# A change to a kernel

A Trainium2 kernel in Tile. Each change is traced through the code before it is run; then its result is given, and at the end why.

## The inputs

From the reference program:

~~~python
D_MODEL = 2048
BATCH = 1
SEQ = 512
DEPTH = 1
HEAD_DIM = 128
N_HEADS = D_MODEL // HEAD_DIM
N_HEADS_A = N_HEADS // 2
N_HEADS_B = N_HEADS - N_HEADS_A
WIDTH_A = N_HEADS_A * HEAD_DIM
WIDTH_B = N_HEADS_B * HEAD_DIM
DIL_CONFIGS = ((128, 1), (512, 4), (2048, 16))
DIL_BLOCK = 128
NSA_KV_GROUPS = 2
NSA_HPG = N_HEADS_B // NSA_KV_GROUPS
KV_WIDTH_B = NSA_KV_GROUPS * HEAD_DIM
CMP_BLOCK = 32
CMP_STRIDE = 16
CMP_HIDDEN = 2 * HEAD_DIM
SEL_BLOCK = 64
SEL_TOP_N = 16
SEL_FORCED_LOCAL = 2
SEL_Q_CHUNK = 64
FORCE_BONUS = 1.0e3
WIN_SIZE = 512
WIN_BLOCK = 128
N_GATES = 3
FFN_HIDDEN = -(-(8 * D_MODEL) // (3 * 256)) * 256
RMS_EPS = 1e-6
NEG_INF = -1e30
COL_SIZES = (WIDTH_A, WIDTH_A, WIDTH_A,
             WIDTH_B,
             KV_WIDTH_B, KV_WIDTH_B,
             KV_WIDTH_B, KV_WIDTH_B,
             KV_WIDTH_B, KV_WIDTH_B,
             N_HEADS_B * N_GATES)
P_IN = sum(COL_SIZES)
kernel_name = "hybrid_dilated_nsa_swiglu_block"
def setup_inputs(seed: int = 0) -> dict:
    key = jax.random.key(seed)
    ks = jax.random.split(key, 20)
    f32 = jnp.float32
    nrm = lambda k, shape, fan_in: jax.random.normal(k, shape, f32) * (fan_in ** -0.5)
    gain = lambda k, shape: 1.0 + 0.02 * jax.random.normal(k, shape, f32)
    return {
        "x": jax.random.normal(ks[0], (BATCH, SEQ, D_MODEL), f32),
        "norm1_g": gain(ks[1], (DEPTH, D_MODEL)),
        "w_in": nrm(ks[2], (DEPTH, D_MODEL, P_IN), D_MODEL),
        "cmp_pe_k": 0.1 * jax.random.normal(ks[3], (DEPTH, CMP_BLOCK, HEAD_DIM), f32),
        "cmp_w1_k": nrm(ks[4], (DEPTH, CMP_BLOCK * HEAD_DIM, CMP_HIDDEN), CMP_BLOCK * HEAD_DIM),
        "cmp_w2_k": nrm(ks[5], (DEPTH, CMP_HIDDEN, HEAD_DIM), CMP_HIDDEN),
        "cmp_pe_v": 0.1 * jax.random.normal(ks[6], (DEPTH, CMP_BLOCK, HEAD_DIM), f32),
        "cmp_w1_v": nrm(ks[7], (DEPTH, CMP_BLOCK * HEAD_DIM, CMP_HIDDEN), CMP_BLOCK * HEAD_DIM),
        "cmp_w2_v": nrm(ks[8], (DEPTH, CMP_HIDDEN, HEAD_DIM), CMP_HIDDEN),
        "grp_norm_a": gain(ks[9], (DEPTH, WIDTH_A)),
        "grp_norm_b": gain(ks[10], (DEPTH, WIDTH_B)),
        "w_out": nrm(ks[11], (DEPTH, WIDTH_A + WIDTH_B, D_MODEL), WIDTH_A + WIDTH_B),
        "norm2_g": gain(ks[12], (DEPTH, D_MODEL)),
        "w_gate": nrm(ks[13], (DEPTH, D_MODEL, FFN_HIDDEN), D_MODEL),
        "w_up": nrm(ks[14], (DEPTH, D_MODEL, FFN_HIDDEN), D_MODEL),
        "w_down": nrm(ks[15], (DEPTH, FFN_HIDDEN, D_MODEL), FFN_HIDDEN),
        "final_g": gain(ks[16], (D_MODEL,)),
    }
def setup_inputs(seed=0):
    import zlib
    import numpy as np
    out = dict(_drawn_inputs(seed))
    spreads = {}
    factors = {'norm1_g': 2.71,
     'cmp_pe_k': 8.0,
     'grp_norm_a': 15.389,
     'grp_norm_b': 15.802,
     'norm2_g': 5.2,
     'final_g': 8.433,
     'cmp_pe_v': 3.109}
    for name, (base, spread) in spreads.items():
        noise = np.random.default_rng([zlib.crc32(name.encode()), seed]).standard_normal(out[name].shape)
        drawn = base * np.exp(spread * noise) if base else spread * noise
        out[name] = __import__('jax').numpy.asarray(drawn.astype(out[name].dtype))
    for name, factor in factors.items():
        out[name] = (out[name] * factor).astype(out[name].dtype)
    return out
~~~

## The kernel

This version passes the check below. Parts that the changes do not touch are left out, as marked.

~~~python
import math
from collections import deque
from contextlib import ExitStack
import numpy as np
import concourse.bass as bass
import concourse.tile as tile
from concourse import mybir
from concourse._compat import with_exitstack
F32 = mybir.dt.float32
F32R = mybir.dt.float32r
AF = mybir.ActivationFunctionType
OP = mybir.AluOpType
S = 512
D = 2048
KB = D // 128
HD = 128
NH = 8
FF = 5632
FB = FF // 128
PH = 4
NPH = FB // PH
PASS2 = tuple(8 * b + a for a in range(8) for b in range(2))
EPS = 1e-6
BIG = 1e30
TWO = 1
AHEAD = (1, 2)
CLOSE = (1, 2, 3, 4)
OFF_QA, OFF_KA, OFF_VA, OFF_QB = 0, 1024, 2048, 3072
OFF_KC, OFF_VC, OFF_KS, OFF_VS, OFF_KW, OFF_VW, OFF_G = 4096, 4352, 4608, 4864, 5120, 5376, 5632
SM_G1, SM_G2, SM_GF, SM_GA, SM_GB, SM_PK, SM_PV = 0, 16, 32, 48, 56, 64, 96
NSM = 128
NCMP = 31
MH, ML, WH, WL = 32, 32, 16, 16
W1_AFTER = {"ks": (0, 0), "kw": (3, 3), "vs": (3, 3), "vw": (2, 2)}
def plan():
    p = [("c", u) for u in range(8)]
    n = 0
    for name in ("ks", "kw", "vs", "vw"):
        for half in range(2):
            p.append(("in", name, 0, half))
            for _ in range(W1_AFTER[name][half]):
                p.append(("w1", n))
                n += 1
    for j in range(NH):
        if j == 4:
            for name in ("ks", "kw", "vs", "vw"):
                for half in range(2):
                    p.append(("in", name, 1, half))
        for name in ("qb", "qa", "ka", "va"):
            for half in range(2):
                p.append(("in", name, j, half))
    for half in (1, 0):
        p += [("out", nb, half) for nb in (range(KB) if half else PASS2)]
    p += [("quad", f, q) for f in range(FB) for q in range(4)]
    return p
IN_OFF = {"ks": OFF_KS, "kw": OFF_KW, "vs": OFF_VS, "vw": OFF_VW, "qb": OFF_QB, "qa": OFF_QA,
          "ka": OFF_KA, "va": OFF_VA}
@with_exitstack
def block_kernel(ctx: ExitStack, tc: tile.TileContext, xt, wst, wdn, smalls, wg, w2c, bias, ident_in, out):
    nc = tc.nc
    ctx.enter_context(tc.manual_schedule())
    units = plan()
    pe, act, dve, pool_e, sp = nc.tensor, nc.scalar, nc.vector, nc.gpsimd, nc.sync
    base = ctx.enter_context(tc.tile_pool(name="base", bufs=1))
    wp = ctx.enter_context(tc.tile_pool(name="wp", bufs=1))
    ps = ctx.enter_context(tc.tile_pool(name="ps", bufs=1, space=bass.MemoryType.PSUM))
    def placed(pool, n, at, **kw):
        return pool.tile([128, n + 64], F32R, **kw)[:, at:at + n]
    sm = base.tile([128, NSM], F32, name="sm")
    ident = base.tile([128, 128], F32, name="ident")
    ones = base.tile([128, 128], F32, name="ones")
    slot = {x: base.tile([128, KB * S + 64], F32R, name="a" + x) for x in "hl"}
    ah = slot["h"][:, MH:MH + KB * S].rearrange("p (a b) -> p a b", b=S)
    al = slot["l"][:, ML:ML + KB * S].rearrange("p (a b) -> p a b", b=S)
    dve.memset(ones, 1.0)
    act.activation(ident[:, :1], ones[:, :1], AF.Copy)
    warm = ps.tile([128, 512], F32, tag="misc", name="warm")
    for _ in range(12):
        pe.matmul(warm[:, :128], ones, ones, start=True, stop=True)
    raws = {}
    state = {"dma": 0, "split": 0}
    LA = 4
    def load_to(n):
        while state["dma"] < min(n, len(units)):
            u = state["dma"]
            t = wp.tile([128, 1024], F32, tag="raw", name="raw", bufs=LA)
            for k in range(2 if u < TWO else 1):
                c = slice(512 * k, 512 * k + 512) if u < TWO else slice(0, 1024)
                sp.dma_start(t[:, c], wst[u][:, c])
            raws[u] = t
            state["dma"] += 1
    late = {}
    jobs = []
    todo_b = deque()
    lag = deque()
    def wsplit(even):
        return (placed(wp, 512, MH if even else WH, tag="wh", name="wh", bufs=5),
                placed(wp, 512, ML if even else WL, tag="wl", name="wl", bufs=5))
    class Job:
        def __init__(self, src, prep=None, post=None, load=None, dst=None, even=False):
            self.src, self.prep, self.post, self.load, self.dst, self.even = src, prep, post, load, dst, even
        def first(self):
            if self.load:
                self.load()
            if self.prep:
                self.prep()
            self.h, self.l = self.dst() if self.dst else wsplit(self.even)
            act.activation(self.h, self.src(), AF.Copy)
        def second(self):
            dve.tensor_tensor(self.l, self.src(), self.h.bitcast(F32), op=OP.subtract)
            if self.post:
                self.post()
    def half_of(u, k):
        return lambda: raws[u][:, 512 * k:512 * k + 512]
    for u, d in enumerate(units):
        if d[0] != "quad":
            for k in range(2):
                jobs.append(Job(half_of(u, k), load=lambda u=u: load_to(u + 1), even=True))
    n_plain = len(jobs)
    total = n_plain + 14 * FB + KB * NPH
    def split_to(n):
        while state["split"] < min(n + 1, len(jobs)):
            i = state["split"]
            jobs[i].first()
            if i:
                jobs[i - 1].second()
            state["split"] += 1
            if state["split"] == total:
                jobs[i].second()
    def mm3(o, wh, wl, mh, ml, start, stop):
        pe.matmul(o, wh, mh, start=start, stop=False)
        pe.matmul(o, wh, ml, start=False, stop=False)
        pe.matmul(o, wl, mh, start=False, stop=stop)
    pos = {"half": 0}
    side_hook = [lambda: None]
    def next_half():
        i = pos["half"]
        pos["half"] += 1
        split_to(i + (AHEAD[i] if i < len(AHEAD) else 3 if i < len(jobs) - KB - 1 else 4))
        if i < n_plain:
            load_to(i // 2 + LA)
        while lag and lag[0][0] <= i:
            lag.popleft()[1]()
        j = jobs[i]
        return j.h, j.l
    def later(n, f):
        i = len(lag)
        while i and lag[i - 1][0] > pos["half"] + n:
            i -= 1
        lag.insert(i, (pos["half"] + n, f))
    def flush():
        while lag:
            lag.popleft()[1]()
    def run_unit(subs):
        for k in range(0, len(subs), 4):
            h, l = next_half()
            for s in range(4):
                o, mh, ml, st, sp_ = subs[k + s]
                mm3(o, h[:, 128 * s:128 * s + 128], l[:, 128 * s:128 * s + 128], mh, ml, st, sp_)
                if s % 2:
                    side_hook[0]()
    class Rsqrt:
        def __init__(self, cols, width, eps=None):
            nt = len(cols)
            p = ps.tile([128, 512], F32, tag="misc", name="prs")
# ... lines 166 to 168 left out
            rs = base.tile([128, 8, 8], F32, tag="rs", name="rs", bufs=2)
# ... lines 170 to 179 left out
        def invert(self):
            dve.tensor_tensor(self.z, self.v, self.y, op=OP.mult)
            dve.tensor_scalar(self.v, self.v, EPS, None, op0=OP.mult)
    class Spread:
        def __init__(self, col):
            self.n = col.shape[-1]
            self.r = base.tile([128, 512], F32, tag="r", name="r", bufs=1)
            for t in range(self.n):
                dve.tensor_scalar(self.r[:, 128 * t:128 * t + 128], ident, col[:, t:t + 1], None, op0=OP.mult)
        def __call__(self, copy=True, tag="misc", bufs=1):
            pb = ps.tile([128, 512], F32, tag=tag, name="prb", bufs=bufs)
            for t in range(self.n):
                c = slice(128 * t, 128 * t + 128)
                pe.matmul(pb[:, c], ones, self.r[:, c], start=True, stop=True)
            if not copy:
                return pb
            act.activation(self.r[:, :128 * self.n], pb[:, :128 * self.n], AF.Copy)
            return self.r
    def tokens(*accs):
        return [[a[:, 128 * t:128 * t + 128] for a in accs] for t in range(accs[0].shape[-1] // 128)]
    def split_act(i, src, gain):
        act.activation(ah[:, i, :], src, AF.Copy, scale=gain)
        dve.scalar_tensor_tensor(al[:, i, :], src, gain, ah[:, i, :].bitcast(F32), op0=OP.mult,
                                 op1=OP.subtract)
    attn = ExitStack()
    ap_ = attn.enter_context(tc.tile_pool(name="attn", bufs=1))
    osb = ap_.tile([128, KB, S], F32, name="osb")
    gates = ap_.tile([128, 4, 32], F32, name="gates")[:, :, :24]
    kc = ap_.tile([128, 64], F32, name="kc")
    acc = ap_.tile([128, 2, S], F32, name="acc")
    cmp_ = ExitStack()
    cp = cmp_.enter_context(tc.tile_pool(name="cmp", bufs=1))
    kvs = cp.tile([128, 2, 2, 16, 2, 2, 32], F32R, name="kvs")
    wgt = cp.tile([128, KB, 24], F32, name="wgt")
    wgs = cp.tile([128, KB, 2, 24], F32R, name="wgs")
    w2 = osb[:, 0, :].rearrange("p (a b) -> p a b", a=4)
    hids = osb[:, 1, :].rearrange("p (s h) -> p s h", s=2)
    hidt = [osb[:, 2, :128].rearrange("p (a r b) -> p a r b", a=2, r=1),
            osb[:, 3, :384].rearrange("p (a g r b) -> p a g r b", a=2, g=2, r=3)]
    def tmp(name="tmp"):
        return ap_.tile([128, S], F32, tag="tmp", name=name, bufs=3)
    sp.dma_start(sm, smalls)
    xc = {}
    def load_x(k):
        t = tmp("xc")
        sp.dma_start(t, xt[k])
        xc[k] = t
# ... lines 227 to 229 left out
    pc = [ps.tile([128, 512], F32, tag=t, name="pc", bufs=2) for t in ("proj", "proj", "sc", "sc")]
    def square(k, x):
        t = acc[:, 0, :] if k == 0 else cp.tile([128, S], F32, tag="ku", name="xsq", bufs=2)
        act.activation(t, x, AF.Square)
        if k:
            dve.tensor_tensor(acc[:, 0, :], acc[:, 0, :], t, op=OP.add)
    for k in range(KB):
        x = xc.pop(k)
        split_act(k, x, sm[:, SM_G1 + k:SM_G1 + k + 1])
        later(0 if k < KB - 1 else -1, lambda k=k, x=x: square(k, x))
        if k + 2 < KB:
            load_x(k + 2)
# ... lines 242 to 251 left out
    pg = ps.tile([128, 512], F32, tag="o", name="pg")
# ... lines 253 to 259 left out
    def kv_low():
        if pend:
            l, u, h = pend.pop()
            dve.tensor_tensor(l, u, h.bitcast(F32), op=OP.subtract)
    def kv_part(s, g, v):
# ... lines 265 to 269 left out
        u = cp.tile([128, S], F32, tag="ku", name="ku", bufs=2)
        uv = u.rearrange("p (i c) -> p i c", i=16)
        n = 32 - v
        if v:
            pool_e.memset(uv[:, :, 31:], 0.0)
        dve.tensor_tensor(uv[:, :, :n], tv[:, :, v:], sm[:, c:c + 16, None].to_broadcast([128, 16, n]), op=OP.add)
        h, l = (kvs[:, s, v, :, i, g, :] for i in range(2))
        act.activation(h, uv, AF.Copy)
# ... lines 278 to 284 left out
    def task():
        (tasks.popleft() if tasks else kv_low)()
    side_hook[0] = task
    def gates_out():
        t = tmp()
        dve.tensor_tensor(t[:48, :], pg[:48, :], r1[:48, :], op=OP.mult)
        p = ps.tile([128, 4, 128], F32, tag="misc", name="pgt")
        for b in range(4):
            pe.transpose(p[:, b, :48], t[:48, 128 * b:128 * b + 128], ident[:48, :48])
        act.activation(gates, p[:, :, :24], AF.Copy)
        dve.tensor_tensor(gates, gates, p[:, :, 24:48], op=OP.add)
        act.activation(gates, gates, AF.Sigmoid)
    hid = {}
    def w1_unit(n):
        s, i = divmod(n, 8)
        if n == 0:
            hid[0] = ps.tile([128, 512], F32, tag="t", name="phid", bufs=2)
            hid[1] = ps.tile([128, 512], F32, tag="t", name="phid", bufs=2)
# ... lines 303 to 314 left out
    def compressed(s):
        pt = ps.tile([128, 512], F32, tag="misc", name="phidt")
# ... lines 317 to 330 left out
        p2 = ps.tile([128, 512], F32, tag="misc", name="pcmp")
# ... lines 332 to 344 left out
    def in_unit(p, half):
        run_unit([(p, ah[:, 8 * half + k, :], al[:, 8 * half + k, :], half == 0 and k == 0,
                   half == 1 and k == 7) for k in range(8)])
    def kvq(tag):
        return ap_ if tag[1] in "sw" else late["pool"]
    def evac(p, tag, scale=None, keep=False):
        t = tmp()
        if scale is None:
            dve.tensor_tensor(t, p, r1, op=OP.mult)
        else:
            dve.scalar_tensor_tensor(t, p, scale, r1, op0=OP.mult, op1=OP.mult)
        ph, pl = (MH, ML) if tag[0] == "k" else (WH, WL)
        h = placed(kvq(tag), S, ph, tag=tag + "h", name=tag + "h")
        l = placed(kvq(tag), S, pl, tag=tag + "l", name=tag + "l")
        act.activation(h, t, AF.Copy)
        dve.tensor_tensor(l, t, h.bitcast(F32), op=OP.subtract)
        return (h, l, t) if keep else (h, l)
    def evac_v(p):
        t = tmp()
        dve.tensor_tensor(t, p, r1, op=OP.mult)
        return t
    def v_turn(t, tag):
        p = ps.tile([128, 512], F32, tag="misc", name="pv")
        for b in range(4):
            pe.transpose(p[:, 128 * b:128 * b + 128], t[:, 128 * b:128 * b + 128], ident)
        h = placed(kvq(tag), S, WH, tag=tag + "h", name=tag + "h")
        l = placed(kvq(tag), S, WL, tag=tag + "l", name=tag + "l")
        act.activation(h, p, AF.Copy)
        dve.tensor_tensor(l, p, h.bitcast(F32), op=OP.subtract)
        return (h, l)
    SCALE = -1.0 / math.sqrt(HD)
    def load_bias(i):
        b = late["pool"].tile([128, 640], F32, tag="bias", name="bias", bufs=2)
        sp.dma_start(b, bias[i])
        return b
    class Att:
        def __init__(self, kind, q, k, v, bias_t, gate, o, first, last, done=None):
            self.kind, self.q, self.k, self.v, self.bias = kind, q, k, v, bias_t
            self.gate, self.o, self.first, self.last, self.done = gate, o, first, last, done
            self.e = {}
            self.s_steps = [self.cmp_s] if kind == "cmp" else [lambda: self.s([3]), lambda: self.s([2]),
                                                               lambda: self.s([1, 0])]
            self.t_steps = [self.cmp_t, self.cmp_pv] if kind == "cmp" else [
                lambda: self.t([3]), lambda: self.t([2]), lambda: self.t([1, 0]), self.pv]
        def scale_rows(self, e, den, t, guard):
            if guard:
                dve.tensor_scalar(den, den, 1e-30, None, op0=OP.max)
            dve.reciprocal(den, den)
            if self.gate is None:
                dve.tensor_scalar(e, e, den, None, op0=OP.mult)
            else:
                dve.tensor_scalar(e, e, den, gates[:, t, self.gate:self.gate + 1], op0=OP.mult, op1=OP.mult)
        def s(self, tiles):
            p = ps.tile([128, 512], F32, tag="sc", name="psc", bufs=2)
            e = late["pool"].tile([128, 128 * sum(t + 1 for t in tiles)], F32, tag=f"e{tiles[0]}", name="e")
            st = late["pool"].tile([128, 4], F32, tag="st", name="st", bufs=4)
# ... lines 401 to 421 left out
        def t(self, tiles):
            p = ps.tile([128, 512], F32, tag="t", name="pt", bufs=2)
# ... lines 424 to 437 left out
        def pv(self):
            vh, vl = self.v()
            if self.first:
                self.o["p"] = ps.tile([128, 512], F32, tag="o", name="po")
            p = self.o["p"]
            for b in range(4):
                q0 = min(b, 2)
                n = 4 - q0
                mh = et_h[:, 3 * b + q0:3 * b + 4, :]
                ml = et_l[:, 3 * b + q0:3 * b + 4, :]
                mm3(p[:, 128 * q0:512], vh[:, 128 * b:128 * b + 128], vl[:, 128 * b:128 * b + 128], mh, ml,
                    self.first and b == 0, self.last and b == 3)
            if self.last:
                self.done(p)
        def cmp_s(self):
            p = ps.tile([128, 512], F32, tag="sc", name="psc", bufs=2)
            e = late["pool"].tile([128, 4, 32], F32, tag="ec", name="ec")
            e3 = late["e3"]
            st = late["pool"].tile([128, 16], F32, tag="stc", name="stc", bufs=2)
            q = self.q[2]
            for t in range(4):
                pe.matmul(p[:, 32 * t:32 * t + 32], q[:, 128 * t:128 * t + 128], self.k, start=True, stop=True)
            for t in range(4):
                dve.tensor_tensor_reduce(e[:, t, :NCMP], p[:, 32 * t:32 * t + NCMP],
                                         self.bias[:, 512 + 32 * t:512 + 32 * t + NCMP], 1.0, 1e29, OP.add,
                                         OP.min, st[:, t:t + 1])
                act.activation(e[:, t, :NCMP], e[:, t, :NCMP], AF.Exp, bias=st[:, t:t + 1], scale=-1.0,
                               accum_out=st[:, 4 + t:5 + t])
            dve.tensor_scalar(st[:, 4:8], st[:, 4:8], 1e-30, None, op0=OP.max)
            dve.reciprocal(st[:, 4:8], st[:, 4:8])
            for t in range(4):
                dve.tensor_scalar(e3[:, t, :, :NCMP], e[:, t, None, :NCMP].to_broadcast([128, 3, NCMP]),
                                  st[:, 4 + t:5 + t], gates[:, t, self.gate:self.gate + 1],
                                  op0=OP.mult, op1=OP.mult)
        def cmp_t(self):
            p = ps.tile([128, 512], F32, tag="t", name="pt", bufs=2)
            for t in range(4):
                pe.transpose(p[:96, 128 * t:128 * t + 128], late["e3"][:, t, :, :], ident)
            src = p.rearrange("p (b q) -> p b q", q=128)
            act.activation(et_h[:96, 0:4, :], src[:96], AF.Copy)
            dve.tensor_tensor(et_h[64:96, 0:4, :], src[64:96], et_h[64:96, 0:4, :].bitcast(F32), op=OP.subtract)
        def cmp_pv(self):
            self.o["p"] = ps.tile([128, 512], F32, tag="o", name="po")
            pe.matmul(self.o["p"], self.v(), et_h[:96, 0:4, :], start=True, stop=False)
    queue = deque()
    now = [0]
    cur = {"s": None, "t": None, "ready": deque(), "turn": 0}
    SLACK = 2
    def step():
        now[0] += 1
        for _ in range(2):
            turn = cur["turn"]
            cur["turn"] ^= 1
            if turn == 0:
                if cur["t"] is None and cur["ready"] and cur["ready"][0][0] + SLACK < now[0]:
                    cur["t"] = cur["ready"].popleft()[1]
                    cur["ti"] = 0
                    cur["tat"] = -9
                a = cur["t"]
                if a is not None:
                    is_pv = cur["ti"] == len(a.t_steps) - 1
                    if is_pv and (cur["tat"] + SLACK > now[0] or (a.v is not None and not a.v.ready())):
                        continue
                    a.t_steps[cur["ti"]]()
                    cur["tat"] = now[0]
                    cur["ti"] += 1
                    if cur["ti"] == len(a.t_steps):
                        cur["t"] = None
                    return True
            else:
                if cur["s"] is None and queue and len(cur["ready"]) == 0:
                    if isinstance(queue[0], Att):
                        cur["s"] = queue.popleft()
                        cur["si"] = 0
                    else:
                        queue.popleft()()
                        return True
                a = cur["s"]
                if a is not None:
                    t = cur["t"]
                    if t is not None and t.kind != "cmp" and a.kind != "cmp" and cur["ti"] <= cur["si"]:
                        continue
                    a.s_steps[cur["si"]]()
                    cur["si"] += 1
                    if cur["si"] == len(a.s_steps):
                        cur["s"] = None
                        cur["ready"].append((now[0], a))
                    return True
        return False
    def idle():
        return not queue and cur["s"] is None and cur["t"] is None and not cur["ready"]
    class V:
        def __init__(self, x=None):
            self.x = x
        def ready(self):
            return self.x is not None
        def __call__(self):
            return self.x
    first_acc = {0: True, 1: True}
    def head_done(i, grp):
        def f(p):
            act.activation(osb[:, i, :], p, AF.Copy)
            a = acc[:, grp, :]
            if first_acc[grp]:
                act.activation(a, p, AF.Square)
                first_acc[grp] = False
            else:
                t = tmp("osq")
                act.activation(t, p, AF.Square)
                pool_e.tensor_tensor(a, a, t, op=OP.add)
        return f
    def proj_block(upto=None):
        return ps.tile([128, 512], F32, tag="proj", name="pp", bufs=2)
    kv = {}
    n1 = 0
    def kv_group(g, w1):
        nonlocal n1
        for name in ("ks", "kw", "vs", "vw"):
            p = proj_block()
            for half in range(2):
                in_unit(p, half)
                if w1:
                    if name == "ks" and half == 0:
                        gates_out()
                    if W1_AFTER[name][half]:
                        while tasks or pend:
                            task()
                    for _ in range(W1_AFTER[name][half]):
                        w1_unit(n1)
                        n1 += 1
                        if n1 in (10, 12):
                            next(comp[0], None)
            if name[0] == "k":
                kv[name] = evac(p, name)
            else:
                kv[name] = V()
                t = evac_v(p)
                queue.append(lambda t=t, name=name, v=kv[name]: setattr(v, "x", v_turn(t, name)))
    kv_group(0, True)
    cmp_.close()
    late["pool"] = attn.enter_context(tc.tile_pool(name="attn2", bufs=1))
    et_h = placed(late["pool"], 13 * 128, MH, name="et_h").rearrange("p (a b) -> p a b", b=128)
    et_l = placed(late["pool"], 13 * 128, ML, name="et_l").rearrange("p (a b) -> p a b", b=128)
    late["e3"] = late["pool"].tile([128, 4, 3, 32], F32, name="ecs")
    dve.memset(late["e3"], 0.0)
    dve.memset(et_h[:, 11, :].bitcast(F32), 0.0)
    dve.memset(et_l[:, 11, :].bitcast(F32), 0.0)
    for _ in range(2):
        queue.appendleft(lambda: next(comp[1], None))
    side_hook[0] = step
    for j in range(NH):
        if j == 4:
            kv_group(1, False)
        g = j // 4
        bb = load_bias(8 + j)
        ba = load_bias(j)
        p = proj_block()
        for half in range(2):
            in_unit(p, half)
        q = evac(p, "qb", SCALE, True)
        o = {}
        queue.append(Att("cmp", q, kc[:, 32 * g:32 * g + 32],
                         V(et_h[:96, 7 + 3 * g, :]), bb, 3 * j, o, True, False))
        queue.append(Att("sel", q, kv["ks"], kv["vs"], bb, 3 * j + 1, o, False, False))
        queue.append(Att("win", q, kv["kw"], kv["vw"], bb, 3 * j + 2, o, False, True, head_done(8 + j, 1)))
        p = proj_block()
        for half in range(2):
            in_unit(p, half)
        q = evac(p, "qa", SCALE)
        p = proj_block()
        for half in range(2):
            in_unit(p, half)
        k = evac(p, "ka")
        v = V()
        queue.append(Att("dil", q, k, v, ba, None, {}, True, True, head_done(j, 0)))
        p = proj_block()
        for half in range(2):
            in_unit(p, half)
            if j == NH - 1 and half == 0:
                for i in range(8):
                    later(i // 2, lambda i=i: split_act(i, osb[:, 8 + i, :], sm[:, SM_GB + i:SM_GB + i + 1]))
        t = evac_v(p)
        queue.append(lambda t=t, v=v: setattr(v, "x", v_turn(t, "va")))
    base_u = units.index(("quad", 0, 0))
    dn_loads = deque((p, nb) for p in range(NPH - 1) for nb in range(KB))
    dn = {}
    def load_dn():
        if dn_loads:
            k = dn_loads.popleft()
            dn[k] = wp.tile([128, 512], F32, tag="rawd", name="rawd", bufs=2)
            sp.dma_start(dn[k], wdn[k[0], k[1]])
    fin = []
    def load_fin(n):
        while len(fin) < min(n, KB // 2):
            k = 2 * len(fin)
            fin.append(wp.tile([128, 1024], F32, tag="raw", name="fin", bufs=LA))
            sp.dma_start(fin[-1].rearrange("p (n c) -> p n c", n=2), wdn[NPH - 1, k:k + 2].rearrange("n p c -> p n c"))
    def quad_jobs(f, order):
        u = base_u + 4 * f
        def q(i, k):
            return raws[u + i][:, 512 * k:512 * k + 512]
        def comb(o, a, b, op):
            return lambda: dve.tensor_tensor(o(), a(), b(), op=op)
        def nxt(i):
            return lambda: load_to(u + 4 + i + 1)
        r = {}
        for k in range(2):
            A11, A21, A22, A12 = (lambda i=i, k=k: q(i, k) for i in range(4))
            if f == 0:
                def s1(A11=A11, A21=A21, A22=A22):
                    comb(A11, A11, A21, OP.subtract)()
                    comb(A21, A21, A22, OP.add)()
                r["P1", k] = Job(A11, load=nxt(-1))
                r["P5", k] = Job(A21, prep=s1)
                r["P7", k] = Job(A11)
                r["P4", k] = Job(A22)
            else:
                r["P1", k] = Job(A11)
                r["P7", k] = Job(A11, prep=comb(A11, A11, A21, OP.subtract))
                r["P4", k] = Job(A22, post=comb(A21, A21, A22, OP.add))
                r["P5", k] = Job(A21)
            r["P6", k] = Job(A22, prep=comb(A22, A22, A11, OP.subtract))
            r["P2", k] = Job(A12)
            r["P3", k] = Job(A12, prep=comb(A12, A12, A22, OP.subtract))
        if f + 1 < FB:
            if f == 0:
                r["P6", 1].post = nxt(1)
                r["P3", 1].post = nxt(3)
            else:
                r["P6", 1].post = nxt(0)
                r["P5", 1].post = nxt(1)
                r["P3", 1].post = nxt(3)
        else:
            r["P6", 1].post = lambda: load_fin(1)
            r["P5", 1].post = lambda: load_fin(2)
            r["P3", 1].post = lambda: load_fin(LA)
        r["P1", 0].even = f in (1, 2) or f % 8 == 5
        return [r[p, k] for p in order for k in range(2)]
    ORDER0 = ("P1", "P5", "P2", "P7", "P4", "P6", "P3")
    ORDER = ("P1", "P7", "P4", "P6", "P5", "P2", "P3")
    def dn_job(p, nb):
        return Job(lambda: dn[p, nb], post=load_dn)
    def kept(nb):
        def f():
            t, n = ("", nb) if nb < 8 else ("B11" if nb < 12 else "T1", nb % 4)
            return tuple(slot[t + x][:, at + 512 * n:at + 512 * n + 512] for x, at in (("h", WH), ("l", WL)))
        return f
    sched = []
    for f in range(FB):
        qj = quad_jobs(f, ORDER if f else ORDER0)
        p = f // PH - 1
        nb = 0
        for i, name in enumerate(ORDER if f else ORDER0):
            sched.append(("q", f, name))
            jobs += qj[2 * i:2 * i + 2]
            if f and f % PH == 0 and i:
                for _ in range(3 if i < 5 else 4):
                    if nb < KB:
                        sched.append(("d", p, nb))
                        jobs.append(dn_job(p, nb))
                        nb += 1
    for nb in range(KB):
        jobs.append(Job(lambda nb=nb: fin[nb // 2][:, 512 * (nb % 2):512 * (nb % 2) + 512], dst=kept(nb),
                        post=(lambda nb=nb: load_fin(nb // 2 + LA + 1)) if nb % 2 else None))
    load_dn()
    load_dn()
    def out_unit(half, tag="proj"):
        p = ps.tile([128, 512], F32, tag=tag, name="pab", bufs=2)
        c = 8 - 8 * half
        run_unit([(p, ah[:, c + k, :], al[:, c + k, :], k == 0, k == 7) for k in range(8)])
        return p
    rest = {}
    def close_attention():
        side_hook[0] = lambda: None
        def norms():
            r = rest["r"] = Rsqrt(tokens(acc[:, 0, :]) + tokens(acc[:, 1, :]), NH * HD)
            r.invert()
        def turn_a():
            rest["a"] = Spread(rest["r"].z[:, :4])
        def turn_q():
            r = rest["r"]
            rest["a"] = rest["a"](False, "o")
            dve.tensor_tensor(r.z[:, 4:], r.y[:, 4:], r.z[:, :4], op=OP.mult)
            rest["q"] = Spread(r.z[:, 4:])
        def close():
            rest["q"] = rest["q"]()
            attn.close()
            ffn = rest["ffn"] = ctx.enter_context(tc.tile_pool(name="ffn", bufs=1))
            for name in ("B11", "T1", "B21", "T4"):
                for x in "hl":
                    slot[name + x] = ffn.tile([128, 2048 + 64], F32R, name=name + x)
                term[name] = tuple(slot[name + x][:, at:at + 2048].rearrange("p (a b) -> p a b", b=256)
                                   for x, at in (("h", MH), ("l", ML)))
            rest["hs"] = ffn.tile([128, KB, S], F32, name="hs")
            for nb in range(KB):
                sp.dma_start(rest["hs"][:, nb, :], xt[nb])
            for nb, p in pab:
                later(nb // 2, lambda nb=nb, p=p: add_b(nb, p))
        for i in range(8):
            later(i // 2, lambda i=i: split_act(8 + i, osb[:, i, :], sm[:, SM_GA + i:SM_GA + i + 1]))
        for n, f in zip(CLOSE, (norms, turn_a, turn_q, close)):
            later(n, f)
    def last_steps():
        step()
        if idle():
            close_attention()
    def add_b(nb, p):
        h = rest["hs"][:, nb, :]
        dve.tensor_tensor(h, h, rest["a"], op=OP.mult)
        dve.tensor_tensor(p, p, rest["q"], op=OP.mult)
        dve.tensor_tensor(h, h, p, op=OP.add)
# ... lines 749 to 751 left out
    for nb in range(KB):
        while "hs" not in rest and (nb == 4 and not idle() or nb == 2 and (queue or cur["s"])):
            step()
        p = out_unit(1, ("proj", "sc", "t")[nb // 2 % 3])
        if "hs" in rest:
            later(0, lambda nb=nb, p=p: add_b(nb, p))
        else:
            pab.append((nb, p))
# ... lines 760 to 762 left out
    def ft(name="ft"):
        return ffn.tile([128, S], F32, tag="ft", name=name, bufs=2)
    sacc = ft("sacc")
    LO, HI = slice(0, 256), slice(256, 512)
    def gain2(nb):
        return sm[:, SM_G2 + nb:SM_G2 + nb + 1]
    def high(name, n, src, gain=1.0):
        act.activation(term[name][0][:, n, :], src, AF.Copy, scale=gain)
    def low(name, n, src, gain=None):
        h, l = (a[:, n, :] for a in term[name])
        if gain is None:
            dve.tensor_tensor(l, src, h.bitcast(F32), op=OP.subtract)
        else:
            dve.scalar_tensor_tensor(l, src, gain, h.bitcast(F32), op0=OP.mult, op1=OP.subtract)
    def terms(nb):
        h, k, n = hs[:, nb, :], hs[:, nb % 8, :], nb % 8
        g, gk = gain2(nb), gain2(nb % 8)
        sq = ps.tile([128, S], F32, tag="sc", name="sq", bufs=2)
        t = ps.tile([128, S], F32, tag="t", name="tm", bufs=2)
        def stt(o, a, b, op):
            dve.scalar_tensor_tensor(o, a, b, t[:, LO] if op != OP.bypass else t[:, HI], op0=OP.mult, op1=op)
        def sums():
            if nb:
                dve.tensor_tensor(sacc, sacc, sq, op=OP.add)
        def squares():
            act.activation(sq if nb else sacc, h, AF.Square)
        if nb < 8:
            def s1():
                dve.tensor_tensor(t[:, LO], h[:, HI], h[:, LO], op=OP.subtract)
                squares()
                high("B11", n, h[:, LO], g)
                high("T1", n, t[:, LO], g)
            def s2():
                sums()
                low("B11", n, h[:, LO], g)
                low("T1", n, t[:, LO], g)
            return [s1, s2]
        def s1():
            squares()
            act.activation(t[:, LO], k[:, HI], AF.Copy, scale=gk)
            high("B21", n, h[:, LO], g)
        def s2():
            dve.scalar_tensor_tensor(t[:, LO], h[:, HI], g, t[:, LO], op0=OP.mult, op1=OP.subtract)
            sums()
            low("B21", n, h[:, LO], g)
            high("T3", n, t[:, LO])
        def s3():
            dve.scalar_tensor_tensor(t[:, HI], k[:, LO], gk, t[:, LO], op0=OP.mult, op1=OP.add)
            low("T3", n, t[:, LO])
            high("T2", n, t[:, HI])
        def s4():
            dve.scalar_tensor_tensor(t[:, LO], h[:, LO], g, t[:, HI], op0=OP.mult, op1=OP.subtract)
            low("T2", n, t[:, HI])
            high("T4", n, t[:, LO])
        def s5():
            low("T4", n, t[:, LO])
        return [s1, s2, s3, s4, s5]
    for i in range(KB):
        nb = PASS2[i]
        p = out_unit(0)
        later(0, lambda nb=nb, p=p: dve.tensor_tensor(hs[:, nb, :], hs[:, nb, :], p, op=OP.add))
        for i, f in enumerate(terms(nb)):
            later(i + 1, f)
    for n in range(8):
        later(4 + n, lambda n=n: high("B22", n, hs[:, 8 + n, HI], gain2(8 + n)))
        later(5 + n, lambda n=n: low("B22", n, hs[:, 8 + n, HI], gain2(8 + n)))
    OPERAND = {"P1": "B11", "P2": "B21", "P3": "B22", "P4": "T4", "P5": "T1", "P6": "T2", "P7": "T3"}
    banks = {n: ps.tile([128, 512], F32, tag=t, name=n, bufs=2)
             for n, t in (("P1", "proj"), ("P7", "proj"), ("P4", "sc"), ("P6", "sc"), ("P3", "t"))}
    banks["P5"] = ps.tile([128, 512], F32, tag="o", name="P5")
    dbanks = {}
    st = {}
    def product(f, name):
        key = {"P2": "P1", "P3": "P5" if f else "P3"}.get(name, name)
        if key == name:
            st[key] = banks[name]
        p = st[key][:, :256]
        th, tl = term[OPERAND[name]]
        for k in range(2):
            h, l = next_half()
            for s in range(4):
                mm(p, h[:, 128 * s:128 * s + 128], l[:, 128 * s:128 * s + 128], th[:, 4 * k + s, :],
                   tl[:, 4 * k + s, :], key == name and k == 0 and s == 0, k == 1 and s == 3)
    def mm(o, wh, wl, mh, ml, start, stop):
        pe.matmul(o, wh, mh, start=start, stop=False, skip_group_check=True)
        pe.matmul(o, wh, ml, start=False, stop=False, skip_group_check=True)
        pe.matmul(o, wl, mh, start=False, stop=stop, skip_group_check=True)
    def finish(f, g, u, c):
        g, u = g[:, c], u[:, c]
        h, l = ah[:, 12 + f % PH, c], al[:, 12 + f % PH, c]
        act.activation(g, g, AF.Silu)
        def up():
            dve.tensor_tensor(u, u, g, op=OP.mult)
            act.activation(h, u, AF.Copy)
        n = 0 if c == LO else 1
        later(n, up)
        later(n + 1, lambda: dve.tensor_tensor(l, u, h.bitcast(F32), op=OP.subtract))
    def after(f, name):
        def x(k):
            return st[k][:, :256]
        def add(o, a, b):
            dve.tensor_tensor(o, a, b, op=OP.add)
        g, u = st.get("g"), st.get("u")
        if name == "P1":
            st["g"] = ft()
            st["u"] = ft() if f else None
            act.activation(st["g"][:, LO], x("P1"), AF.Copy)
        elif name == "P6":
            add(g[:, HI], g[:, LO], x("P6"))
            add(u[:, LO], g[:, HI], x("P7"))
            if not f:
                dve.tensor_tensor(g[:, LO], x("P1"), st["r2"][:, LO], op=OP.mult)
                add(u[:, HI], u[:, LO], x("P5"))
                add(u[:, LO], u[:, LO], x("P4"))
                add(g[:, HI], g[:, HI], x("P5"))
        elif name == "P5":
            add(u[:, HI], u[:, LO], x("P5"))
            add(u[:, LO], u[:, LO], x("P4"))
        elif name == "P2":
            dve.tensor_tensor(g[:, LO], x("P1"), st["r2"][:, LO], op=OP.mult)
            if f == FB - 1:
                finish(f, g, u, LO)
        elif name == "P3":
            add(g[:, HI], g[:, HI], x("P5" if f else "P3"))
            dve.tensor_tensor(g[:, HI], g[:, HI], st["r2"][:, HI], op=OP.mult)
            finish(f, g, u, HI if f == FB - 1 else slice(0, 512))
    def down(ph, nb):
        n = nb % (3 if ph else 2)
        if n not in dbanks:
            dbanks[n] = banks["P3"] if not n else (ps.tile([128, 512], F32, tag="t", name="pd", bufs=2) if n == 1 else
                                                ps.tile([128, 512], F32, tag="misc", name="pd"))
        p = dbanks[n]
        h, l = next_half()
        for i in range(PH):
            mm3(p, h[:, 128 * i:128 * i + 128], l[:, 128 * i:128 * i + 128], ah[:, 12 + i, :], al[:, 12 + i, :],
                i == 0, i == PH - 1)
        def add():
            if not ph:
                dve.tensor_tensor(hs[:, nb, :], hs[:, nb, :], st["inv"], op=OP.mult)
            dve.tensor_tensor(hs[:, nb, :], hs[:, nb, :], p, op=OP.add)
        later(1, add)
    for kind, a, b in sched:
        if kind == "d":
            down(a, b)
            continue
        f, name = a, b
        product(f, name)
        if f == 0:
            if name == "P7":
                r = st["rs2"] = Rsqrt(tokens(sacc), D, rab.v[:, :4])
                r.invert()
                dve.tensor_tensor(r.z, r.z, rab.y[:, :4], op=OP.mult)
            if name == "P6":
                st["inv"] = Spread(st["rs2"].z)(False)
                st["r2"] = Spread(st["rs2"].y)(tag="t", bufs=2)
                st["u"] = ft()
            if name in ("P1", "P6", "P3"):
                later(0 if name == "P1" else 1, lambda name=name: after(0, name))
        elif name in ("P1", "P6", "P5", "P2", "P3"):
            later({(FB - 1, "P2"): 0, (FB - 1, "P3"): 3}.get((f, name), 1), lambda f=f, name=name: after(f, name))
    def last():
        todo = deque()
        sacc = ft("sacc")
        sqt = ft("sqt")
        eps = st["rs2"].v
        w = {}
        sq = deque()
        def scaled(r, nb, n, th):
            h = hs[:, nb:nb + n, (LO, HI)[th]]
            dve.tensor_tensor(h, h, r[:, None, :256].to_broadcast([128, n, 256]), op=OP.mult)
            sp.dma_start(out[th, :, nb:nb + n, :], h)
        def square(nb, th):
            c = (LO, HI)[th]
            h = hs[:, nb, c]
            if nb == 0:
                act.activation(sacc[:, c], h, AF.Square)
            else:
                t = sqt[:, (LO, HI)[nb % 2]]
                act.activation(t, h, AF.Square)
                if nb < KB - 1:
                    (dve if nb > 12 else pool_e).tensor_tensor(sacc[:, c], sacc[:, c], t, op=OP.add)
            act.activation(h, h, AF.Copy, scale=sm[:, SM_GF + nb:SM_GF + nb + 1])
        r = None
        for th in range(2):
            c = (LO, HI)[th]
            for nb in range(KB):
                p = ps.tile([128, 512], F32, tag=("proj", "sc", "t")[nb % 3], name="pl", bufs=2)
                if not th:
                    w[nb] = next_half()
                wh, wl = w[nb]
                for i in range(PH):
                    mm3(p[:, :256], wh[:, 128 * i:128 * i + 128], wl[:, 128 * i:128 * i + 128],
                        ah[:, 12 + i, c], al[:, 12 + i, c], i == 0, i == PH - 1)
                if th and nb == 3:
                    r = Rsqrt(tokens(sacc[:, LO], sqt[:, HI]), D, eps[:, :2])
                h = hs[:, nb, c]
                for _ in range((1, 0, 2)[(2, 4).index(nb) + 1 if th and nb in (2, 4) else 0]):
                    if sq:
                        square(*sq.popleft())
                dve.tensor_tensor(h, h, p[:, :256], op=OP.add)
                sq.append((nb, th))
                if th and nb == 4:
                    r = Spread(r.y)
                if th and nb == 5:
                    r = r()
                    todo.extend((r, k, 2, 0) for k in range(0, KB, 2))
                if todo:
                    scaled(*todo.popleft())
        while sq:
            square(*sq.popleft())
        r = Rsqrt(tokens(sacc[:, HI], sqt[:, HI]), D, eps[:, 2:])
        r = Spread(r.y)(False)
        for k, n in ((0, 2), (2, 2), (4, 4), (8, 4), (12, 4)):
            scaled(r, k, n, 1)
    flush()
    last()
def _constants():
    ident = np.eye(128, dtype=np.float32)
    slopes = 2.0 ** (-8.0 * np.arange(1, 17) / 16.0)
    p = np.arange(128)[:, None]
    r = p - (np.arange(512)[None, :] - 384)
    mult = ((r <= 128).astype(np.float64) + (r % 4 == 0) + (r % 16 == 0)) * (r >= 0)
    logm = np.where(mult > 0, np.log(np.maximum(mult, 1)), 0.0)
    t = 128 * np.arange(4)[None, :, None] + p[:, :, None]
    rc = t - (16 * np.arange(32)[None, None, :] + 31)
    bias = np.zeros((16, 128, 640), np.float32)
    for j in range(8):
        sa, sb = slopes[2 * j], slopes[2 * j + 1]
        bias[j, :, :512] = np.where(mult > 0, sa * r - logm, BIG)
        bias[8 + j, :, :512] = np.where(r >= 0, sb * r, BIG)
        bias[8 + j, :, 512:] = np.where(rc >= 0, sb * rc, BIG).reshape(128, 128)
    return ident, bias
def _layout(a):
    x = np.asarray(a["x"])[0]
    xt = np.ascontiguousarray(x.T).reshape(16, 128, 512)
    units = plan()
    w_in, w_out = np.asarray(a["w_in"])[0], np.asarray(a["w_out"])[0]
    w_gate, w_up, w_down = (np.asarray(a[k])[0] for k in ("w_gate", "w_up", "w_down"))
    w1 = [np.asarray(a[k])[0] for k in ("cmp_w1_k", "cmp_w1_v")]
    wst = np.empty((len(units), 128, 1024), np.float32)
    def cols(w, c, half):
        return w[1024 * half:1024 * half + 1024, c:c + 128].reshape(8, 128, 128).transpose(1, 0, 2)
    for i, u in enumerate(units):
        if u[0] == "c":
            b = w_in[256 * u[1]:256 * u[1] + 256, OFF_KC:OFF_KC + 512].reshape(2, 128, 512).transpose(1, 0, 2)
        elif u[0] == "w1":
            s, n = divmod(u[1], 8)
            b = w1[s][512 * n:512 * n + 512].reshape(4, 128, 256).transpose(1, 0, 2)
        elif u[0] == "in":
            b = cols(w_in, IN_OFF[u[1]] + 128 * u[2], u[3])
        elif u[0] == "out":
            b = cols(w_out, 128 * u[1], u[2])
        else:
            b = cols((w_gate, w_up)[u[2] in (1, 2)], 128 * u[1], u[2] > 1)
        wst[i] = b.reshape(128, 1024)
    wdn = np.ascontiguousarray(w_down.reshape(NPH, PH, 128, KB, 128).transpose(0, 3, 2, 1, 4))
    wdn = wdn.reshape(NPH, KB, 128, 512)
    sm = np.zeros((128, NSM), np.float32)
    for off, k, n in ((SM_G1, "norm1_g", 16), (SM_G2, "norm2_g", 16), (SM_GF, "final_g", 16),
                      (SM_GA, "grp_norm_a", 8), (SM_GB, "grp_norm_b", 8)):
        sm[:, off:off + n] = np.asarray(a[k]).reshape(n, 128).T
    for off, k in ((SM_PK, "cmp_pe_k"), (SM_PV, "cmp_pe_v")):
        sm[:, off:off + 32] = np.asarray(a[k])[0].T
    wg = np.ascontiguousarray(w_in[:, OFF_G:OFF_G + 24].reshape(16, 128, 24).transpose(1, 0, 2))
    w2 = np.stack([np.asarray(a[k])[0].reshape(2, 128, 128) for k in ("cmp_w2_k", "cmp_w2_v")])
    w2 = np.ascontiguousarray(w2.reshape(4, 128, 128).transpose(1, 0, 2))
    ident, bias = _constants()
    return {"xt": xt, "wst": wst, "wdn": wdn, "smalls": sm, "wg": wg, "w2c": w2, "bias": bias, "ident_in": ident}
_OUT = (2, 128, KB, 256)
def kernel(**inputs):
    import concourse.bacc as _bacc
    from concourse.bass_utils import run_bass_kernel_spmd as _run
    nc = _bacc.Bacc("TRN2", target_bir_lowering=False, num_devices=1,
                    dynamic_dma_scratch_size=2048)
    laid = _layout(inputs)
    arrays, args = {}, []
    for name, a in laid.items():
        arrays[f"in_{name}_dram"] = a
        args.append(nc.dram_tensor(f"in_{name}_dram", a.shape, mybir.dt.from_np(a.dtype),
                                   kind="ExternalInput").ap())
    args.append(nc.dram_tensor("out_0_dram", _OUT, F32, kind="ExternalOutput").ap())
    with tile.TileContext(nc) as tc:
        block_kernel(tc, *args)
    r = _run(nc, [arrays], core_ids=[0])
    y = r.results[0]["out_0_dram"].reshape(_OUT)
    y = y.transpose(0, 3, 2, 1)
    return np.ascontiguousarray(y.reshape(1, S, D))
~~~

## The check

Each version is built for the chip and then run in the instruction-level simulator with its race detector on. The run must end, and the outputs must be finite and agree with the reference within bounds. A version can fail by a data race, a semaphore race, a deadlock, NaN or inf, wrong values, a read of memory that it has not written, or a refusal by the build. The simulator fills memory that was never written with NaN and refuses most reads of bytes that still belong to an earlier tile. Tile gives a tile its slot at its first write; tiles of one tag take their slots in the order in which the code first writes them, while other ready work may be reordered; a deadlock over slots is found when the kernel is built.

## Change 1, to the kernel above

~~~diff
--- before.py
+++ after.py
@@ -31,7 +31,7 @@
 NSM = 128
 NCMP = 31
 MH, ML, WH, WL = 32, 32, 16, 16
-W1_AFTER = {"ks": (0, 0), "kw": (3, 3), "vs": (3, 3), "vw": (2, 2)}
+W1_AFTER = {"ks": (0, 0), "kw": (0, 3), "vs": (4, 3), "vw": (3, 3)}
 def plan():
     p = [("c", u) for u in range(8)]
     n = 0
@@ -557,7 +557,7 @@
             for half in range(2):
                 in_unit(p, half)
                 if w1:
-                    if name == "ks" and half == 0:
+                    if name == "kw" and half == 0:
                         gates_out()
                     if W1_AFTER[name][half]:
                         while tasks or pend:
@@ -615,7 +615,7 @@
             in_unit(p, half)
             if j == NH - 1 and half == 0:
                 for i in range(8):
-                    later(i // 2, lambda i=i: split_act(i, osb[:, 8 + i, :], sm[:, SM_GB + i:SM_GB + i + 1]))
+                    later(i // 3, lambda i=i: split_act(i, osb[:, 8 + i, :], sm[:, SM_GB + i:SM_GB + i + 1]))
         t = evac_v(p)
         queue.append(lambda t=t, v=v: setattr(v, "x", v_turn(t, "va")))
     base_u = units.index(("quad", 0, 0))
@@ -972,7 +972,7 @@
             square(*sq.popleft())
         r = Rsqrt(tokens(sacc[:, HI], sqt[:, HI]), D, eps[:, 2:])
         r = Spread(r.y)(False)
-        for k, n in ((0, 2), (2, 2), (4, 4), (8, 4), (12, 4)):
+        for k, n in ((0, 4), (4, 4), (8, 4), (12, 2), (14, 2)):
             scaled(r, k, n, 1)
     flush()
     last()
~~~

### Trace

1. The hunks, in order:
   - `W1_AFTER` moves most of the 16 w1 units later among the `in` units. This affects the stream order in `plan()`, w1's place in `kv_group`, and when `comp[0]` is resumed.
   - `gates_out()` moves from after ks half 0 to after kw half 0. It touches `pg` (tag "o"), a `tmp` tile, "misc" tile `pgt`, and `gates`.
   - `later(i // 2, ...)` becomes `later(i // 3, ...)` for the eight group-B `split_act` calls. They read `osb[:, 8 + i, :]` and write `ah/al[:, i, :]`.
   - The final store groups become (0,4),(4,4),(8,4),(12,2),(14,2), on `hs` and `out`.

2. w1 counts. Old: 3+3+3+3+2+2 = 16. New: 3+4+3+3+3 = 16. `plan()`, `_layout` and `kv_group` all use the same table, so stream and consumer stay aligned. Running `n1`: kw half 1 gives 3, vs half 0 gives 7, vs half 1 gives 10, vw half 0 gives 13, vw half 1 gives 16. The values 10 and 12 are both met, so `comp[0]` is still resumed twice.

3. Are the kv tasks finished before w1 unit 0? The drain `while tasks or pend: task()` now runs at kw half 1, just before the first `w1_unit`. The bodies of `w1_unit`, `compressed` and `kv_part` are partly left out. All 16 units still precede `cmp_.close()`, and between the two `comp[0]` resumptions the printed lines issue only `evac_v` and an `in` unit, with no new "misc" tile. Nothing printed breaks here.

4. Is `gates_out` still early enough? The first printed reader of `gates` is `cmp_s`, after `kv_group(0, True)`. The next printed "o" tile comes from `cmp_pv`, later still. `r1` also serves `evac` through head 7, so it is still live. Closed.

5. Store groups: 4+4+4+2+2 = 16, starting at 0, 4, 8, 12 and 14. Every block is stored once.

6. The `later` delays. Old values for i = 0..7: 0,0,1,1,2,2,3,3. New: 0,0,0,1,1,1,2,2. Let P be `pos["half"]` after va half 0 of j = 7. Halves P and P+1 belong to va half 1; P+2 and P+3 are the first `out_unit(1)`. Overwriting `ah[:, 0..7]` is fine, since va half 1 reads blocks 8..15. Calls i = 6 and 7 now run inside `next_half` at P+2, before that half's matmuls and hooks; formerly they ran at P+3.

7. Is `osb[:, 15, :]` written before P+2? Its writer is `head_done(8 + j, 1)` with j = 7, run by the `pv` of the last "win" Att through `step`. `run_unit` calls the hook twice per half, so a block has 8 hooks and head 7 has 32 before the out units. cmp, sel and win are queued only after hook 8. The best case, with no leftover work:
   - Hook 9: `cmp_s`, ready at 9. `9 + SLACK < now` holds first at 12.
   - Hook 12: `cmp_t`. 13: sel s0. 14: `cmp_pv`. 15, 16: sel s1, s2; ready at 16.
   - Hook 19: sel t0. 20: win s0. 21: t1. 22: s1. 23: t2. 24: win s2, ready at 24. 25: sel `pv`.
   - Hook 26: nothing, since 26 < 26 is false. 27: win t0. 28: dil s0. 29: win t1. 30: dil s1. 31: win t2. 32: dil s2.
   - Hook 33: win `pv`, since `31 + 2 > 33` is false; `self.done(p)` writes `osb[:, 15, :]`.

8. Can hook 33 come sooner? Success at hook 9 leaves `turn` at 0 whatever its earlier value, and the chain is then fixed. Leftover work from dil of head 6 only delays it. No printed drain lies between va and the first out unit: the `while` before `out_unit` acts at nb = 2 and 4 only.

9. Hook 33 is the first hook of half P+2, after two of its four sub-products, hence after `next_half` for P+2 has returned. In the old code `split_act(7)` ran at P+3, after hooks 33 and 34. Now `split_act(7, osb[:, 15, :], ...)` is traced first: `act.activation(ah[:, 7, :], src, ...)` and the `dve.scalar_tensor_tensor` read bytes whose writer comes later in the code. Tile can order that later write only after the reads.

10. Does anything else write block 15 first? The printed scratch uses of `osb` are blocks 0 to 3 (`w2`, `hids`, `hidt`), and head 14 writes block 14. Calls i = 0..6 read heads 8..14, written while j was at most 6 or early in head 7. Only i = 7 is early. No printed line fills block 15 before the read.

11. Weighing: the w1 shift, the gate move and the store groups hold on the printed lines. The group-B split of head 15 is issued one half before its producer on every schedule. The forecast is a read of never-written memory in `osb[:, 15, :]`; NaN further on would only be its consequence.

Verdict before the run: it reads memory that it has not written, or goes out of bounds (chance of passing: 4 in 100).

### Result

The version read memory that it had not written, or went out of bounds.

~~~text
RuntimeError: Attempt to read data for sbuf tensor osb_89 (id: 11) accessed memory that's uninitialized
~~~

## Trying a fix

Steps 7 and 9 found this fault. The message's `osb_89` is the tile `osb`, unwritten at block 15 when call i = 7 of `later(i // 3, ...)` reads it. That call needs delay 3; calls 0 to 6 can keep theirs.

~~~diff
--- before.py
+++ after.py
@@ -616,5 +616,5 @@
             if j == NH - 1 and half == 0:
                 for i in range(8):
-                    later(i // 3, lambda i=i: split_act(i, osb[:, 8 + i, :], sm[:, SM_GB + i:SM_GB + i + 1]))
+                    later(3 if i == 7 else i // 3, lambda i=i: split_act(i, osb[:, 8 + i, :], sm[:, SM_GB + i:SM_GB + i + 1]))
         t = evac_v(p)
         queue.append(lambda t=t, v=v: setattr(v, "x", v_turn(t, "va")))
~~~

Call 7 returns to half P+3, after the win `pv` at hook 33 has written `osb[:, 15, :]`, and before the P+3 matmuls that read `ah[:, 7, :]` and `al[:, 7, :]`. Calls 0 to 6 read heads finished earlier. No tile or count is added. What remains is a fault that the early stop hid, in the final store groups or in values from the moved w1 units; the groups cover 16 blocks once, so the risk is small. Chance of passing: 94 in 100.

The patched version passed the check.

The run confirms the forecast: with only call 7 back at delay 3, the simulator accepts the version, which was not run on a chip. The patch cures the fault, since the read of block 15 again follows its writer in the code. It gives up the shorter delay for that call alone; calls 0 to 6 keep `i // 3`. The w1 shift, gate move and store groups passed together, so no run proves each alone.

## Why change 1 failed

The rule comes from the code and the message: a block that `split_act` reads must be written earlier in the code than the read, and a deferred call is traced where `next_half` or `flush` runs it. Before the change, `i // 2` gave the last call delay 3, so the hooks of half P+2 came first and the "win" `pv` had been issued.

A chip would be harmed too (not run): the split would take stale SBUF bytes into `ah[:, 7, :]` and `al[:, 7, :]`, operands of the output projection.

The trace in hindsight. The forecast before the first run was right. Steps 7 and 9 decided it; the recount agrees with both. Head 6's leftover dil `pv` lands at hook 8, so the best case is the actual one.

Step 3 is false in "the printed lines issue only `evac_v` and an `in` unit": two `w1_unit` calls, `w1_unit(10)` and `w1_unit(11)`, also fall between the resumptions at `n1` 10 and 12. It also rested on the left-out bodies of `w1_unit`, `compressed` and `kv_part`. Step 11 is false in "one half before its producer": the split runs in half P+2 itself, ahead of hook 33 in that same half, as step 9 has it. The count of hook 33 also takes it that the left-out lines 749 to 751 keep a side hook that calls `step` and add no earlier drain; the two runs agree with that. Step 10 rested on printed writers only; the message bears it out as far as it names `osb`.

The patched version leaves the w1 shift, the gate move and the store groups as they were, so the simulator accepts those three together. No second fault showed.

To carry over. When a change shortens the delay of a deferred read whose producer is issued by a step queue, count the hooks up to the producer and compare with the half at which the deferred call now runs, for the last item above all.
